# A change to a kernel

A Trainium2 kernel in raw Bass. Each change is traced through the code before it is run; then its result is given, and at the end why.

## The inputs

From the reference program:

~~~python
D_MODEL = 1024
BATCH = 1
SEQ = 256
DEPTH = 1
DEC_BATCH = 1
DEC_SEQ = 64
PAST_LEN = 256
CHUNK = 64
QBLOCK = 128
RMS_EPS = 1e-6
SSM_GROUPS = 32
SSM_GROUP_CH = 16
SSM_WIDTH = SSM_GROUPS * SSM_GROUP_CH
SSM_STATE = 64
DT_MIN = 0.001
DT_MAX = 0.1
MLA_HEADS = 8
QK_NOPE = 64
QK_ROPE = 32
QK_HEAD = QK_NOPE + QK_ROPE
V_HEAD = 64
Q_LORA = 384
KV_LORA = 256
ROPE_BASE = 10000.0
MLA_WIDTH = MLA_HEADS * V_HEAD
MEM_TOKENS = 256
MEM_HEADS = 4
MEM_HEAD = 128
MEM_WIDTH = MEM_HEADS * MEM_HEAD
N_BRANCHES = 3
IN_WIDTH = SSM_WIDTH + Q_LORA + KV_LORA + QK_ROPE + MEM_WIDTH + N_BRANCHES * D_MODEL
N_EXPERT_GROUPS = 4
EXPERTS_PER_GROUP = 8
N_EXPERTS = N_EXPERT_GROUPS * EXPERTS_PER_GROUP
TOP_K_IN_GROUP = 2
EXPERT_FF = 256
kernel_name = "hybrid_s5_mla_memxattn_hiermoe_stream_step"
~~~

The reference program's inputs, by name, type and shape:

~~~text
x_prompt: float32 [1, 256, 1024]
x_sample: float32 [1, 64, 1024]
cache_mla_ckv: float32 [1, 1, 256, 256]
cache_mla_kpe: float32 [1, 1, 256, 32]
cache_ssm_re: float32 [1, 1, 32, 64]
cache_ssm_im: float32 [1, 1, 32, 64]
cache_mem_k: float32 [1, 1, 256, 4, 128]
cache_mem_v: float32 [1, 1, 256, 4, 128]
mem_prompt: float32 [1, 256, 1024]
g_attn: float32 [1, 1024]
w_in: float32 [1, 1024, 4768]
ssm_a_re: float32 [1, 32, 64]
ssm_a_im: float32 [1, 32, 64]
ssm_log_dt: float32 [1, 32]
ssm_b_re: float32 [1, 32, 64, 16]
ssm_b_im: float32 [1, 32, 64, 16]
ssm_c_re: float32 [1, 32, 16, 64]
ssm_c_im: float32 [1, 32, 16, 64]
ssm_d: float32 [1, 512]
w_glu: float32 [1, 512, 2048]
g_qlat: float32 [1, 384]
w_uq: float32 [1, 384, 768]
g_kvlat: float32 [1, 256]
w_ukv: float32 [1, 256, 1024]
g_qn: float32 [1, 96]
g_kn: float32 [1, 96]
w_o_mla: float32 [1, 512, 1024]
g_mem: float32 [1, 1024]
w_mem_kv: float32 [1, 1024, 1024]
g_mqn: float32 [1, 128]
g_mkn: float32 [1, 128]
w_o_mem: float32 [1, 512, 1024]
w_out: float32 [1, 1024, 1024]
g_ffn: float32 [1, 1024]
w_rg: float32 [1, 1024, 4]
b_rg: float32 [1, 4]
w_re: float32 [1, 1024, 32]
b_re: float32 [1, 4, 8]
w_e1: float32 [1, 32, 1024, 256]
w_e3: float32 [1, 32, 1024, 256]
w_e2: float32 [1, 32, 256, 1024]
~~~

## The kernel

This version passes the check below. Parts that the changes do not touch are left out, as marked.

~~~python
import math
from contextlib import ExitStack
import numpy as np
import concourse.bass as bass
from concourse import mybir
F32 = mybir.dt.float32
I32 = mybir.dt.int32
ALU = mybir.AluOpType
ACT = mybir.ActivationFunctionType
AX = mybir.AxisListType
D = 1024
KD = D // 128
SEQ, DEC, PAST, MEMT = 256, 64, 256, 256
TOK = SEQ + DEC
TILES = [(0, 128), (128, 128), (256, 64)]
NT = len(TILES)
# ... lines 17 to 26 left out
NG, EPG = 4, 8
NE, FF = NG * EPG, 256
B = 32
PAIRS, TEAM = NE // 2, 128 // B
TEAMS = NE // TEAM
# ... lines 32 to 36 left out
UPS, DOWNS = 7, 6
# ... lines 38 to 44 left out
def layout(parts):
    at, out = 0, {}
# ... lines 47 to 102 left out
KQ_UNITS = [("k", j, half) for j in range(5) for half in (0, 1)] + [("q", t, half) for t in range(NT) for half in (0, 1)]
# ... lines 104 to 184 left out
    for src in (1, 0):
# ... lines 186 to 231 left out
LAST_WOUT = [("wout", 2, 0), ("wout", 2, 1), ("wout", 0, 2)]
SUMS = [(2, (0, 1)), (0, (0,)), (0, (1,)), (1, (0,)), (1, (1,))]
ADDS = sum(len(cs) for _, cs in SUMS)
# ... lines 235 to 243 stand in the diff
def emptier(unit):
    if unit[0] in ("mem", "mla"):
        return "act"
    return "dve" if unit[0].startswith("out") else "act"
def units_in_order():
    out = [(("xT", t, g), ("dve", "act")[g]) for t in range(NT) for g in range(2)]
    out += [(("u", 0), "act"), ("par", "act")] + [(("u", m), "act") for m in range(1, 4)]
# ... lines 251 to 277 left out
NORM_HEADS = {"x": 1, "m": 1, "ql": 1, "ck": 1, "qm": MH, "mk": MH, "kq": 4, "f": 1}
# ... lines 279 to 286 left out
class Steps:
    def __init__(self, eng, own):
        self.eng, self.own, self.count = eng, own, {}
    def mark(self, ins, sem=None, by=1):
        sem = self.own if sem is None else sem
        ins.then_inc(sem, by)
        self.count[sem] = self.count.get(sem, 0) + by
        return sem, self.count[sem]
# ... lines 295 to 297 left out
def build(nc, a, o, scratch):
    ctx = ExitStack()
    with ctx:
# ... lines 301 to 313 left out
        (X,), _ = place(at0, ("X", [128, NT, D]))
        (cst, halves), at2 = place(at1, ("cst", [128, NCONST]), ("halves", [128, 4]))
        (sums, rstd, means), at3 = place(at2, ("sums", [128, len(NORMS), 4]), ("rstd", [128, len(NORMS), 4]), ("means", [128, len(NORMS), 4]))
        (hid, hidT, WG, tmp, rid_ov), _ = place(at2, ("hid", [128, 2, 128]), ("hidT", [128, 2, 128]), ("WG", [128, TOK]), ("tmp", [128, NT, 128]),
                                          ("rid_ov", [128, 2, NT]))
# ... lines 319 to 334 left out
        (yb, xg, S, Sg, xT), at_routes = place(at5, ("yb", [128, 2, D // 2]), ("xg", [128, D]), ("S", [128, NT, 128]), ("Sg", [128, NT, 128]),
                                               ("xT", [128, KD, 128]))
        (wr, brow, lg, r8, i8, ex4, prod, gf), at7 = place(
            at6, ("wr", [128, KD, NG + NE]), ("brow", [128, NG + NE]), ("lg", [128, NT, 40]), ("r8", [128, 4, NT, 8]),
            ("i8", [128, 2, NT, 8], mybir.dt.uint32), ("ex4", [128, 3, NT, NG]), ("prod", [128, NT, EPG, NG]), ("gf", [128, KD]))
# ... lines 340 to 358 left out
        (trig, wB, wC, rotA, rotB, hS, tab0), at12 = place(
            at11, ("trig", [128, 2, GP, BASE]), ("wB", [128, 2, 4, 128]), ("wC", [128, 2, 4, 128]),
            ("rotA", [128, 2, TOK]), ("rotB", [128, 2, TOK]), ("hS", [128, STATES, 2, TOK]), ("tab0", [128, 2, TOK]))
        tabs = (tab0, tab1)
        (finrow,), _ = place(at11, ("finrow", [GP, 4, 128]))
        (hT, oTmem, oTmla), at13 = place(at12, ("hT", [128, KD, TOK]), ("oTmem", [128, 4, TOK]), ("oTmla", [128, 4, TOK]))
        (gsmall,), _ = place(at12 + size(hT.shape) + size(oTmem.shape), ("gsmall", [128, QL + KVL + 2 * QK + 2 * MD]))
        late = max(at13, at8 + 4 * 16384 + 5 * 8192)
# ... lines 367 to 372 stand in the diff
        def crossed(t):
            return (crossed0, crossed1)[t // 2][:, t % 2, :]
        (s5raw, dtraw), _ = place(late + 10240, ("s5raw", [GP, 5, 128]), ("dtraw", [GP, 2]))
        E13, E2 = [None] * UPS, [None] * DOWNS
        at = at8
        for kind, n in (("up", 0), ("up", 1), ("down", 0), ("down", 1), ("up", 2), ("up", 3), ("down", 2), ("down", 3), ("down", 4)):
            if kind == "up":
                (E13[n],), at = place(at, (f"E13_{n}", [128, 2, KD, FF]))
            else:
                (E2[n],), at = place(at, (f"E2_{n}", [128, 2, D]))
        (E2[5], E13[4], E13[5], E13[6]), at15 = place(late, ("E2_5", [128, 2, D]), *[(f"E13_{n}", [128, 2, KD, FF]) for n in (4, 5, 6)])
        PS = ctx.enter_context(nc.psum_tensor("PS", [128, 8, 512], F32))
        BU, YB, FIRST_ROWS = 5, 7, 5
        LAST_RANKS = len(UNITS) % RING
        def const(name, rows_=128):
            x, y = CONST[name] if name in CONST else EARLY[name]
            return (cst if name in CONST else early)[0:rows_, x:y]
        ident = const("ident")
# ... lines 391 to 396 left out
        names = """x0_loaded x1_loaded x2_loaded x_again gx_loaded params_loaded ident_loaded const_loaded early_loaded warm_ready gains_loaded mem_loaded s5_loaded cache_loaded
            gffn_loaded router_loaded psum_full emptied_act emptied_dve sums_ready rstd_ready h_ready mem_ready
            s5_raw_ready s5_scaled s5_mag_ready s5_reduced s5_sin_ready s5_den s5_rden s5_padded s5_angles s5_trig turn_tables
            bu_full bu_free h_state y_full y_skipped y_square y_inner y_tanh z_ready finals_copied finals_full
            finals_out ql_ready ck_ready qm_ready mk_ready scores_max shares_ready kq_ready gcol_ready gcol_loaded merged h2_ready
# ... lines 402 to 408 stand in the diff
        down_loaded = [sem(f"down_loaded{i}") for i in range(DOWNS)]
        def bank(key):
# ... lines 411 to 452 left out
        e13_src = [a["w_e1"][0].rearrange("e (p k) n -> p e k n", k=KD), a["w_e3"][0].rearrange("e (p k) n -> p e k n", k=KD)]
# ... lines 454 to 457 left out
        def _(sp):
            st = Steps(sp, None)
            stored = []
            def store(dst, src):
                stored.append(st.mark(sp.dma_start(dst, src), s["stored"], 16))
# ... lines 463 to 467 left out
            for t, (f, n) in enumerate(TILES):
                src = xp[f:f + n, :] if t < 2 else xs
                sp.dma_start(X0[0:n, t, :], src).then_inc(s[f"x{t}_loaded"], 16)
# ... lines 471 to 483 left out
            sp.dma_start(memT[:, 0:4, :].rearrange("p k n -> p (k n)"),
                         a["g_mem"][0].partition_broadcast(128)).then_inc(s["mem_loaded"], 16)
# ... lines 486 to 496 left out
            for dst, name in ((g_ql, "g_qlat"), (g_kv, "g_kvlat"), (g_qn, "g_qn"), (g_kn, "g_kn"), (g_mq, "g_mqn"), (g_mk, "g_mkn")):
                sp.dma_start(dst, a[name][0].partition_broadcast(128)).then_inc(s["gains_loaded"], 16)
# ... lines 499 to 518 left out
            for t, (f, n) in enumerate(TILES):
                sp.wait_ge(s["ck_ready"], t + 1)
                j = KEY_OF_TILE[t]
                store(o["ckv_p"][f:f + n, :] if t < 2 else o["ckv_s"], ckv[0:n, j, 0:KVL])
                store(o["kpe_p"][f:f + n, :] if t < 2 else o["kpe_s"], ckv[0:n, j, KVL:])
# ... lines 524 to 526 left out
            for t, (f, n) in enumerate(TILES):
                sp.dma_start(X[0:n, t, :], xp[f:f + n, :] if t < 2 else xs).then_inc(s["x_again"], 16)
            sp.wait_ge(s["h_state"], GP)
            sp.dma_start(grow[:], a["g_ffn"][0].partition_broadcast(128)).then_inc(s["gffn_loaded"], 16)
            sp.wait_ge(s["finals_out"], 1)
# ... lines 532 to 538 stand in the diff
                for j0, j1 in ((0, 2),) if e < NE - 1 else ((0, 1), (1, 2)):
                    sp.dma_start(E2[e % DOWNS][:, j0:j1, :], e2_src[:, e, j0:j1, :])                        .then_inc(down_loaded[e % DOWNS] if j0 == 0 else s["last_down_loaded"], 16)
            def done(key):
# ... lines 542 to 552 stand in the diff
            load_chunk(CHUNK_NO["glu1"])
            load_up(1)
            load_down(1)
            load_chunk(CHUNK_NO["glu2"])
            st.after(stored[-1])
            load_up(2)
            load_up(3)
            load_chunk(CHUNK_NO["wout0"])
            done(("outB", KD - 1))
            load_down(2)
            load_chunk(CHUNK_NO["wout1"])
            load_chunk(CHUNK_NO["wout2"])
            load_down(3)
            load_down(4)
            sp.wait_ge(s["merged"], KD)
            load_down(5)
# ... lines 569 to 589 stand in the diff
                sp.wait_ge(s["y_mm"], PAIRS)
                with sp.Fori(0, OV_TEAMS) as i:
                    sp.wait_ge(s["ov_done"], i + 1)
                    for b in range(TEAM):
                        e = sp.value_load(ovi[0:1, bass.ds(TEAM * i + b, 1)], min_val=0, max_val=NE - 1)
                        for n in range(2):
                            sp.dma_start(E13[b][:, n, :, :], e13_src[n][:, bass.ds(e, 1), :, :].rearrange("p e k n -> p (e k) n"))\
# ... lines 597 to 608 stand in the diff
            mm = nc.tensor.matmul
            def begin(key):
                n = UNIT_NO[key]
# ... lines 612 to 693 left out
            def s5_turn(q):
# ... lines 695 to 701 left out
                mm(PS[:, BU + 1, 0:TOK], wB[x:x + 32, 1, t, :], crossed(t)[x:x + 32], start=True, stop=True).then_inc(s["bu_full"], 1)
# ... lines 703 to 720 left out
            def attention(kind, units, step, m):
# ... lines 722 to 731 left out
                    if step == "S":
                        for x in range(nh):
                            for c in range(parts):
# ... lines 735 to 737 left out
                                else:
                                    k0 = 0 if t < 2 else 256
# ... lines 740 to 742 left out
                    elif step == "PT":
                        pe.wait_ge(s["shares_ready"], unit0 + m + 1)
                        at = 0
# ... lines 746 to 751 left out
                    else:
                        emptied((kind, "PT", m))
                        across_ = 1 if mem_ else 2
                        for i in range(heads // across_):
                            for b, rows_ in enumerate(kb):
                                for r in range(across_):
                                    c, x = divmod(across_ * i + r, nh)
                                    h = h0 + across_ * i + r
                                    at = 128 * (x * len(kb) + b) + n * c
# ... lines 761 to 785 left out
            def latents_up(m):
                what, j, half = KQ_UNITS[m]
# ... lines 788 to 795 left out
            def heads_transposed(m):
                what, j, half = KQ_UNITS[m]
# ... lines 798 to 856 left out
            def first_ranks():
                pe.wait_ge(s["onehot_ready"], 1)
                pe.wait_ge(s["const_loaded"], 16)
                mm(PS[:, YB, 0:NE], const("upper"), both[:, 0, :], start=True, stop=True).then_inc(s["rank_full"], 1)
            def next_ranks():
                pe.wait_ge(s["onehot_ready"], 2)
                mm(PS[:, YB, NE:2 * NE], const("upper"), both[:, 1, :], start=True, stop=False)
                mm(PS[:, YB, NE:2 * NE], const("ones"), both[:, 0, :], start=False, stop=True).then_inc(s["rank_full"], 1)
                for t in range(NT - 1):
                    mm(PS[:, LAST_RANKS, 0:2 * NE], const("ones"), both[:, t:t + 1, :].broadcast_to([128, 2, NE]), start=(t == 0), stop=False)
            def last_ranks():
                pe.wait_ge(s["onehot_ready"], NT)
                mm(PS[:, LAST_RANKS, 0:NE], const("upper", DEC), both[0:DEC, 2, :], start=False, stop=False)
                mm(PS[:, LAST_RANKS, NE:2 * NE], const("ones", DEC), both[0:DEC, 2, :], start=False, stop=True).then_inc(s["rank_full"], 1)
# ... lines 871 to 917 left out
            pe.wait_ge(s["emptied_dve"], sum(1 for _, w in UNITS if w == "dve"))
# ... lines 919 to 927 left out
            def weight_transposes(full):
                for t, (f, n) in enumerate(TILES):
                    ins = nc.tensor.transpose(PS[:, 7, f:f + n], Sg[0:n, t, :], ident[0:n, 0:n])
                ins.then_inc(full, 1)
            def spread(g):
                pe.wait_ge(s["gated"], g + 1)
                if g > 0:
                    pe.wait_ge(s["sum_added"], added_by(len(SUMS) * (g - 1) + 3))
                weight_transposes(s["weights_full"])
# ... lines 937 to 955 stand in the diff
                    for j in range(2):
                        r = 64 * n + B * j
                        ins = mm(PS[r:r + B, 2 + par, 0:FF], xT[:, k, place_ + B * n:place_ + B * n + B],
                                 E13[slot][:, :, k, 128 * j:128 * j + 128], start=(k == 0), stop=(k == KD - 1))
                return ins
            def hid_transpose(p):
                par = p % 2
# ... lines 963 to 965 left out
                nc.tensor.transpose(PS[:, 4, 0:128], hid[:, par, :], ident).then_inc(s["ht_full"], 1)
            def down(p):
                for e in (2 * p, 2 * p + 1):
                    pe.wait_ge(down_loaded[e % DOWNS], 16 * (e // DOWNS + 1))
                pe.wait_ge(s["ht_ready"], p + 1)
                if p > 0:
                    pe.wait_ge(s["y_dve"], p)
                    pe.wait_ge(s["y_act"], p)
                second = (s["last_down_loaded"], 16) if p == PAIRS - 1 else None
                down_products([(2 * p + n) % DOWNS for n in range(2)], p % 2, second).then_inc(s["y_mm"], 1)
            def down_products(slots, par, second=None):
                for j in range(2):
                    if j == 1 and second is not None:
                        pe.wait_ge(*second)
                    for c in range(2):
                        for n, slot in enumerate(slots):
                            r = 64 * c + B * n
                            ins = mm(PS[r:r + B, 5, :], hidT[:, par, 64 * n + B * j:64 * n + B * j + B],
                                     E2[slot][:, j, 512 * c:512 * c + 512], start=(j == 0), stop=(j == 1))
                return ins
            def sum_products(n):
                t, cs = SUMS[n % len(SUMS)]
                f, rows_ = TILES[t]
                for c in cs:
                    r = 64 * c if len(cs) > 1 else 0
                    ins = mm(PS[r:r + rows_, sum_bank(n), :], WG[:, f:f + rows_], yb[:, c, :], start=True, stop=True)
                return ins
            def add_team(g, ns):
                for n in ns:
                    m = len(SUMS) * g + n
                    if n == 0:
                        pe.wait_ge(s["weights_ready"], g + 1)
                        pe.wait_ge(s["y_dve"], 2 * g + 2)
# ... lines 999 to 1013 stand in the diff
                    choose(p // 2 + 1)
                hid_transpose(p)
                if p > 0 and p % 2 == 0:
                    add_team(p // 2 - 1, range(3, len(SUMS)))
                elif p % 2 == 1 and p < PAIRS - 1:
# ... lines 1019 to 1028 stand in the diff
                    rows_done(0, s["ov_rows_full"])
                    pe.wait_ge(s["ov_rows_ready"], 2 * i + 2)
                    row_transposes(s["ov_xt_full"])
# ... lines 1032 to 1035 left out
                    for h in range(2):
# ... lines 1037 to 1040 left out
                        nc.tensor.transpose(PS[:, 4, 0:128], hid[:, h, :], ident).then_inc(s["ov_ht_full"], 1)
# ... lines 1042 to 1044 left out
                        down_products([2 * h, 2 * h + 1], h).then_inc(s["ov_y_mm"], 1)
                    pe.wait_ge(s["ov_weights_ready"], i + 1)
                    pe.wait_ge(s["ov_y_dve"], 2 * i + 2)
                    for n in range(len(SUMS)):
                        if n >= 2:
                            pe.wait_ge(s["ov_added"], ADDS * i + added_by(n - 2))
                        sum_products(n).then_inc(s["ov_sum_full"], 1)
        @block.scalar
        def _(act):
            st = Steps(act, s["act_step"])
            fn = nc.scalar.activation
# ... lines 1056 to 1078 left out
            for t, (f, n) in enumerate(TILES):
                act.wait_ge(s[f"x{t}_loaded"], 16)
# ... lines 1081 to 1090 left out
            def s5_functions():
                act.wait_ge(s["s5_scaled"], 1)
                fn(s5tmp[:, 2, :], s5tmp[:, 0, :], ACT.Exp).then_inc(s["s5_mag_ready"], 1)
                act.wait_ge(s["s5_reduced"], 1)
                fn(s5tmp[:, 5, :], s5tmp[:, 4, :], ACT.Sin).then_inc(s["s5_sin_ready"], 1)
                fn(s5tmp[:, 6, :], s5tmp[:, 4, :], ACT.Sin, scale=0.5).then_inc(s["s5_sin_ready"], 1)
# ... lines 1097 to 1172 left out
            def query_latents(t):
                f, n = TILES[t]
                if t == 0:
                    act.wait_ge(s["stored"], 16 * 10)
# ... lines 1177 to 1180 left out
            def latents_up(m):
                what, j, half = KQ_UNITS[m]
# ... lines 1183 to 1200 left out
            def heads_transposed(m):
                what, j, half = KQ_UNITS[m]
# ... lines 1203 to 1212 left out
            def y_squared(t):
# ... lines 1214 to 1216 left out
                fn(gelu[:, t % 2, :], uT[:, t, :], ACT.Square).then_inc(s["y_square"], 1)
            def y_tanh(t):
                act.wait_ge(s["y_inner"], t + 1)
                fn(gelu[:, t % 2, :], gelu[:, t % 2, :], ACT.Tanh, scale=math.sqrt(2 / math.pi)).then_inc(s["y_tanh"], 1)
            run = {"mkT": memory_keys, "qmT": memory_queries, "qlT": query_latents, "ckT": key_latents, "kq": latents_up,
                   "kqT": heads_transposed, "s5T": s5_operand, "finals": last_states, "z0": y_squared, "z2": y_tanh}
            for kind, *which in MIDDLE:
# ... lines 1224 to 1227 left out
                elif kind.startswith("gate"):
                    if (kind, which[0]) == ("gateA", 0):
                        act.wait_ge(s["stored"], 16 * 10)
# ... lines 1231 to 1245 left out
            fn(ex4[:, 1], ex4[:, 0], ACT.Exp).then_inc(s["logits_exp"], 1)
            act.wait_ge(s["logits_in"], 2)
            fn(rs[:, 5, :], rs[:, 4, :], ACT.Exp).then_inc(s["logits_exp"], 1)
            def copies(g, full, dst, ready, *after, banks=0):
                for h in range(2):
# ... lines 1251 to 1253 left out
                    fn(dst[:, 512 * h:512 * h + 512], PS[:, banks + h, :], ACT.Copy).then_inc(ready, 1)
            xT_flat = xT[:].rearrange("p k n -> p (k n)")
            def row_copies(g):
                copies(g, s["rows_full"], xg, s["rows_ready"], *([(s["xt_full"], 2 * g)] if g > 0 else []),
                       banks=0 if g > 0 else FIRST_ROWS)
            def x_copies(g):
                copies(g, s["xt_full"], xT_flat, s["xt_ready"], *([(s["ab_full"], 2 * g)] if g > 0 else []))
            def weight_copy(g):
                act.wait_ge(s["weights_full"], g + 1)
# ... lines 1263 to 1268 stand in the diff
                if p >= 2:
                    act.wait_ge(s["ht_full"], p - 1)
                fn(hid[:, par, :], PS[:, 2 + par, 0:128], ACT.Tanh, scale=0.5).then_inc(s["tanh_ready"], 1)
            def y_copy(p):
# ... lines 1273 to 1279 stand in the diff
                gate(p)
                if p % 2 == 0:
                    weight_copy(p // 2)
                elif p < PAIRS - 1:
                    row_copies(p // 2 + 1)
# ... lines 1285 to 1290 stand in the diff
                    act.wait_ge(s["ov_rows_full"], 2 * i + 2)
                    for h in range(2):
                        fn(xg[:, 512 * h:512 * h + 512], PS[:, h, :], ACT.Copy).then_inc(s["ov_rows_ready"], 1)
                    act.wait_ge(s["ov_xt_full"], 2 * i + 2)
                    for h in range(2):
                        fn(xT_flat[:, 512 * h:512 * h + 512], PS[:, h, :], ACT.Copy).then_inc(s["ov_xt_ready"], 1)
                    act.wait_ge(s["ov_weights_full"], i + 1)
                    fn(WG[:], PS[:, 7, 0:TOK], ACT.Copy).then_inc(s["ov_weights_ready"], 1)
                    for h in range(2):
                        act.wait_ge(s["ov_ab"], 2 * i + h + 1)
                        fn(hid[:, h, :], PS[:, 2 + h, 0:128], ACT.Tanh, scale=0.5).then_inc(s["ov_tanh"], 1)
        @block.vector
        def _(dve):
            st = Steps(dve, s["dve_step"])
# ... lines 1305 to 1308 left out
            def link(ins, sem_=None):
                st.after(st.mark(ins, sem_))
# ... lines 1311 to 1331 left out
                st.mark(V_.tensor_tensor(hT[:, 0:4, f:f + n], src, gx[:, 0:4, None].broadcast_to([128, 4, n]), ALU.mult), s["emptied_dve"])
# ... lines 1333 to 1355 left out
            while n < BASE:
# ... lines 1357 to 1359 left out
                c0, s0 = cosT[:, :, 0:n], sinT[:, :, 0:n]
# ... lines 1361 to 1422 left out
            def attention(kind, units, step, m):
                unit0 = 0 if kind == "mem" else len(MEM_UNITS)
                def shares(m):
# ... lines 1426 to 1431 left out
                    V_.tensor_tensor(p, p, w[:, 2, 0:nh, None].broadcast_to([128, nh, nk]), ALU.mult).then_inc(s["shares_ready"], 1)
                if step == "PT" and m == len(units) - 1:
                    shares(m)
                if step == "S":
# ... lines 1436 to 1443 left out
                    if kind == "mla" and t < 2:
                        mask = const(f"mask{t}")[0:n, None, :].broadcast_to([n, nh, nk])
                        link(V_.scalar_tensor_tensor(heads, heads, SCALE_MLA, mask, ALU.mult, ALU.add))
                        V_.tensor_reduce(w[:, 0, 0:nh], heads, AX.X, ALU.max, negate=True).then_inc(s["scores_max"], 1)
# ... lines 1448 to 1468 left out
            def heads_up(m):
                what, j, half = KQ_UNITS[m]
# ... lines 1471 to 1488 left out
                    link(V_.scalar_tensor_tensor(mergedT[:, d, :], mergedT[:, d, :], 1.0, src, ALU.add, ALU.mult), s["emptied_dve"])
# ... lines 1490 to 1492 left out
                    link(V_.scalar_tensor_tensor(m, gateB[:, d, :], 1.0, src, ALU.add, ALU.mult), s["emptied_dve"])
# ... lines 1494 to 1527 left out
                link(V_.scalar_tensor_tensor(m, gsig[:, d % 2, :], 1.0, src, ALU.add, ALU.mult), s["emptied_dve"])
# ... lines 1529 to 1535 left out
            dve.wait_ge(s["router_loaded"], 16 * 5)
            V_.tensor_tensor(wr[:], wr[:], gf[:, :, None].broadcast_to([128, KD, NG + NE]), ALU.mult).then_inc(s["router_ready"], 1)
            link(V_.memset(lg[:], NEG))
            link(V_.memset(ovf[:], float(NE - 1)))
            def residual(g, t):
                n = TILES[t][1]
                d0, nd = DGROUPS[g]
                src = full(("wout", g, t))
                for r, part in column_parts(n, 128 * nd):
                    x = X[0:n, t, 128 * d0 + part.start:128 * d0 + part.stop]
                    st.mark(V_.scalar_tensor_tensor(x, src[r:r + n, 0:part.stop - part.start], 0.5, x, ALU.mult, ALU.add),
                            s["emptied_dve"] if part.stop == 128 * nd else None)
            def normed(t, cols=slice(0, D)):
                n = TILES[t][1]
                scaled_rows(h2[0:n, t, cols], X[0:n, t, cols], norm(("f", t)), grow[0:n, cols], s["h2_ready"])
# ... lines 1551 to 1557 stand in the diff
            rank2, j2, ex2, pos2, home = (rs[:, x:x + 2, :] for x in (12, 14, 16, 18, 6))
            at_home = home[:, :, :, None]
            def in_group(ts):
# ... lines 1561 to 1575 stand in the diff
                    at_ = st.mark(V_.max(r8[:, 2, t, :], r8[:, 1, t, :]))
                st.after(at_)
                for t in tiles:
                    at_ = st.mark(V_.max_index(i8[:, 1, t, :], r8[:, 2, t, :], r8[:, 1, t, :]))
                st.after(at_)
            def experts(ts):
                nt = ts.stop - ts.start
                link(V_.tensor_copy(ek2[:, :, ts], i8[:, 1, ts, 0:2].rearrange("p t k -> p k t")))
                link(V_.scalar_tensor_tensor(ek2[:, :, ts], rs[:, 0:1, ts].broadcast_to([128, 2, nt]), float(EPG), ek2[:, :, ts], ALU.mult, ALU.add))
                link(V_.tensor_tensor(Ek[:, 0:2, ts], const("iota")[:, None, None, 0:NE].broadcast_to([128, 2, nt, NE]),
                                      ek2[:, :, ts, None].broadcast_to([128, 2, nt, NE]), ALU.is_equal))
                V_.tensor_tensor(Ek[:, 2, ts], Ek[:, 0, ts], Ek[:, 1, ts], ALU.add).then_inc(s["onehot_ready"], 1)
# ... lines 1588 to 1591 left out
            def homes(ts, ranks):
                dve.wait_ge(s["rank_full"], ts.stop)
# ... lines 1594 to 1611 left out
            def choose(x, tiles):
                for t in tiles:
                    at_ = st.mark(first_places(t, x))
# ... lines 1615 to 1620 left out
            def weigh(x):
                for k in range(2):
                    for t in range(NT):
                        at_ = st.mark(gated_places(k, t, x))
# ... lines 1625 to 1641 left out
            residual(0, 2)
            experts(only[1])
            homes(only[1], PS[:, YB, NE:2 * NE])
# ... lines 1645 to 1651 stand in the diff
            st.mark(V_.tensor_reduce(rs[:, 8, :], ex4[:, 1], AX.X, ALU.add))
            normed(2, slice(0, 512))
            homes(only[2], PS[:, LAST_RANKS, 0:NE])
            normed(2, slice(512, D))
# ... lines 1656 to 1690 left out
            dve.sem_inc(s["ov_done"], 1)
# ... lines 1692 to 1694 left out
            def hidden_products(par, half, n, ready):
                h, ab = hid[:, par, :], PS[:, 2 + par, :]
                V_.scalar_tensor_tensor(h, h, 1.0, ab[:, 0:128], ALU.add, ALU.mult).then_inc(half, 1)
                dve.wait_ge(half, n + 1)
                V_.tensor_tensor(h, h, ab[:, 128:256], ALU.mult).then_inc(ready, 1)
            def hid_copy(p):
                par = p % 2
                dve.wait_ge(s["ht_full"], p + 1)
                if p >= 2:
                    dve.wait_ge(s["y_mm"], p - 1)
                V_.tensor_copy(hidT[:, par, :], PS[:, 4, 0:128]).then_inc(s["ht_ready"], 1)
            def y_copy(p):
# ... lines 1707 to 1713 stand in the diff
                dve.wait_ge(s["gated"], g)
                x = ridg[:, :, :, g:g + 1]
                choose(x, range(NT))
                weigh(x)
            def sums_of(n):
                t, cs = SUMS[n % len(SUMS)]
                rows_ = TILES[t][1]
                for c in cs:
                    r = 64 * c if len(cs) > 1 else 0
                    x = X[0:rows_, t, 512 * c:512 * c + 512]
                    yield V_.tensor_tensor(x, x, PS[r:r + rows_, sum_bank(n), :], ALU.add)
            def add_team(g, ns):
                for n in ns:
                    m = len(SUMS) * g + n
                    dve.wait_ge(s["sum_full"], m + 1)
                    for ins in sums_of(m):
                        ins.then_inc(s["sum_added"], 1)
            for p in range(PAIRS):
                if p % 2 == 1 and p < PAIRS - 1:
                    next_team(p // 2 + 1)
                hidden(p)
                if p > 0 and p % 2 == 0:
                    add_team(p // 2 - 1, range(3))
                hid_copy(p)
                if p > 0 and p % 2 == 0:
                    add_team(p // 2 - 1, range(3, len(SUMS)))
# ... lines 1740 to 1748 stand in the diff
                    for t in range(NT):
                        first_places(t, x).then_inc(s["ov_step"], 1)
                    dve.wait_ge(s["ov_step"], OV_STEPS * i + 3)
                    for t in range(NT):
                        all_places(t, x).then_inc(s["ov_chosen"], 1)
                    for k in range(2):
                        for t in range(NT):
                            gated_places(k, t, x).then_inc(s["ov_step"], 1)
                    dve.wait_ge(s["ov_step"], OV_STEPS * i + 9)
                    all_gated().then_inc(s["ov_gated"], 1)
                    V_.tensor_scalar(rid_ov[:], rid_ov[:], 128.0, None, ALU.subtract).then_inc(s["ov_step"], 1)
                    for h in range(2):
# ... lines 1761 to 1763 left out
                        V_.tensor_copy(hidT[:, h, :], PS[:, 4, 0:128]).then_inc(s["ov_ht_ready"], 1)
                        dve.wait_ge(s["ov_y_mm"], 2 * i + h + 1)
                        V_.tensor_copy(yb[64 * h:64 * h + 64, 0, :], PS[0:64, 5, :]).then_inc(s["ov_step"], 1)
                        V_.tensor_copy(yb[64 * h:64 * h + 64, 1, :], PS[64:128, 5, :]).then_inc(s["ov_y_dve"], 1)
                    dve.wait_ge(s["ov_step"], OV_STEPS * i + OV_STEPS)
                    dve.wait_ge(s["ov_y_dve"], 2 * i + 2)
                    for n in range(len(SUMS)):
                        dve.wait_ge(s["ov_sum_full"], len(SUMS) * i + n + 1)
                        for ins in sums_of(n):
                            ins.then_inc(s["ov_added"], 1)
                    dve.wait_ge(s["ov_added"], ADDS * i + ADDS)
                    dve.sem_inc(s["ov_done"], 1)
        @block.gpsimd
        def _(pool):
            st = Steps(pool, s["pool_step"])
            g_ = nc.gpsimd
            def link(ins, sem_=None):
                st.after(st.mark(ins, sem_))
            def norms(first, last):
                for n in range(first, last):
                    key = NORMS[n]
                    rows_, heads = norm_rows(key), NORM_HEADS[key[0]]
# ... lines 1786 to 1793 left out
            pool.wait_ge(*emptied_at(UNIT_NO["par"]))
            tt, ts = g_.tensor_tensor, g_.tensor_scalar
# ... lines 1796 to 1801 left out
            c1 = 6.28125
# ... lines 1803 to 1845 left out
            def turn_tables(q):
# ... lines 1847 to 1859 left out
                g_.tensor_copy(T[:, :, SEQ:TOK], T[:, :, 0:DEC]).then_inc(s["turn_tables"], 1)
# ... lines 1861 to 1894 left out
~~~

## The check

Each version is built for the chip and then run in the instruction-level simulator with its race detector on. The run must end, and the outputs must be finite and agree with the reference within bounds. A version can fail by a data race, a semaphore race, a deadlock, NaN or inf, wrong values, a read of memory that it has not written, or a refusal by the build. The simulator fills memory that was never written with NaN and refuses most reads of bytes that still belong to an earlier tile.

## Change 1, to the kernel above

~~~diff
--- before.py
+++ after.py
@@ -235,9 +235,11 @@
 OV_STEPS = 3 + 6 + 1 + 2
 def added_by(n):
     return ADDS * (n // len(SUMS)) + sum(len(cs) for _, cs in SUMS[:n % len(SUMS) + 1])
-LAST_SUMS = len(SUMS) * (TEAMS - 1)
 def sum_bank(m):
-    return (6, 7, 0, 1, 2)[m - LAST_SUMS] if m >= LAST_SUMS else 6 + m % len(SUMS) % 2
+    return 6 + m % len(SUMS) % 2
+LAST_TILES = (2, 0, 1)
+LAST_BANKS = {(2, 0): (6, 0), (2, 1): (6, 64), (0, 0): (7, 0), (0, 1): (0, 0), (1, 0): (1, 0), (1, 1): (2, 0)}
+LAST_K = 6
 MIDDLE = middle()
 NOT_UNITS = ("turn_in", "turn_scan", "turn_back", "norm_qm", "norm_mk", "norm_kq", "norm_ql", "norm_ck",
              "z0", "z1", "z2", "z3", "last_y", "finals")
@@ -367,6 +369,7 @@
         (uT, gelu, mtmp, mergedT, *W), at14 = place(late, ("uT", [128, 4, TOK]), ("gelu", [128, 2, TOK]), ("mtmp", [128, 2, TOK]),
                                                     ("mergedT", [128, KD, TOK]), *[(f"W{i}", [128, WSLOT]) for i in range(WSLOTS)])
         gsig = gelu
+        last_rows, last_weights = xg[:, 0:512], xg[0:64, 512:512 + TOK]
         (crossed0,), crossed_end = place(at4 + size(bbar.shape) + size(btmp.shape), ("crossed0", [128, 2, TOK]))
         (crossed1,), _ = place(late + size(uT.shape) + size(gelu.shape), ("crossed1", [128, 2, TOK]))
         assert crossed_end <= at4 + 10240
@@ -402,7 +405,7 @@
             router_ready logits_in logits_exp onehot_ready rank_full chosen ov_ready gated rows_full rows_ready weights_full weights_ready xt_full xt_ready
             ab_full tanh_ready hid_ready ht_full ht_ready y_mm y_dve y_act sum_full sum_added
             ov_w ov_chosen ov_gated ov_rows_full ov_rows_ready ov_weights_full ov_weights_ready ov_xt_full ov_xt_ready ov_ab ov_tanh ov_hid ov_ht_full ov_ht_ready ov_y_mm ov_y_dve ov_sum_full
-            ov_added ov_step ov_done stored pe_passed act_step dve_step pool_step dve_moe ov_half last_up_loaded last_down_loaded first_half rest0_loaded rest1_loaded""".split()
+            ov_added ov_step ov_done stored pe_passed act_step dve_step pool_step dve_moe ov_half last_up_loaded last_down_loaded weights_moved last_y last_full last_act last_dve""".split()
         s = {n: sem(n) for n in names}
         chunk_loaded = [sem(f"chunk_loaded{i}") for i in range(WSLOTS)]
         up_loaded = [sem(f"up_loaded{i}") for i in range(UPS)]
@@ -532,7 +535,7 @@
             for n, name in enumerate(("sre_p", "sim_p", "sre_s", "sim_s")):
                 store(o[name], finrow[:, n, :])
             def load_up(e):
-                for k0, k1 in ((0, KD),) if e < NE - 1 else ((0, KD // 2), (KD // 2, KD)):
+                for k0, k1 in ((0, KD),) if e < NE - 1 else ((0, LAST_K), (LAST_K, KD)):
                     for n in range(2):
                         sp.dma_start(E13[e % UPS][:, n, k0:k1, :], e13_src[n][:, e, k0:k1, :])                            .then_inc(up_loaded[e % UPS] if k0 == 0 else s["last_up_loaded"], 16)
             def load_down(e):
@@ -542,11 +545,11 @@
                 sp.wait_ge(s["psum_full"], UNIT_NO[key] + 1)
             load_chunk(CHUNK_NO["glu0"])
             sp.wait_ge(s["y_skipped"], 4)
-            sp.dma_start(wr[:, :, NE:], a["w_rg"][0].rearrange("(p k) n -> p k n", k=KD)).then_inc(s["router_loaded"], 16)
-            sp.dma_start(wr[:, :, 0:NE], a["w_re"][0].rearrange("(p k) n -> p k n", k=KD)).then_inc(s["router_loaded"], 16)
+            sp.dma_start(wr[:, :, 0:NG], a["w_rg"][0].rearrange("(p k) n -> p k n", k=KD)).then_inc(s["router_loaded"], 16)
+            sp.dma_start(wr[:, :, NG:], a["w_re"][0].rearrange("(p k) n -> p k n", k=KD)).then_inc(s["router_loaded"], 16)
             sp.dma_start(gf[:], a["g_ffn"][0].rearrange("(p k) -> p k", k=KD)).then_inc(s["router_loaded"], 16)
-            sp.dma_start(brow[:, NE:], a["b_rg"][0].partition_broadcast(128)).then_inc(s["router_loaded"], 16)
-            sp.dma_start(brow[:, 0:NE], a["b_re"][0].rearrange("g e -> (g e)").partition_broadcast(128)).then_inc(s["router_loaded"], 16)
+            sp.dma_start(brow[:, 0:NG], a["b_rg"][0].partition_broadcast(128)).then_inc(s["router_loaded"], 16)
+            sp.dma_start(brow[:, NG:], a["b_re"][0].rearrange("g e -> (g e)").partition_broadcast(128)).then_inc(s["router_loaded"], 16)
             done(("mla", "O", len(MLA_UNITS) - 1))
             load_up(0)
             load_down(0)
@@ -569,21 +572,19 @@
             done(LAST_WOUT[NT - 1])
             for e in range(4, UPS):
                 load_up(e)
-            for k0 in (0, KD // 2):
-                sp.wait_ge(s["first_half"] if k0 == 0 else s["ab_full"], 1)
-                for e in range(2):
-                    for n in range(2):
-                        sp.dma_start(E13[e][:, n, k0:k0 + KD // 2, :], e13_src[n][:, e + UPS, k0:k0 + KD // 2, :])\
-                            .then_inc(up_loaded[e] if k0 == 0 else s[f"rest{e}_loaded"], 16)
             for p in range(PAIRS):
-                if p > 0 and 2 * p + UPS < NE:
+                ups, downs = (range(2 * p + n, min(2 * p + 2 + n, NE)) for n in (UPS, DOWNS))
+                if ups:
                     sp.wait_ge(s["ab_full"], p + 1)
-                    for e in range(2 * p, min(2 * p + 2, NE - UPS)):
-                        load_up(e + UPS)
-                if 2 * p + DOWNS < NE:
+                for e in ups:
+                    if e != NE - 2:
+                        load_up(e)
+                if downs:
                     sp.wait_ge(s["y_mm"], p + 1)
-                    for e in range(2 * p, min(2 * p + 2, NE - DOWNS)):
-                        load_down(e + DOWNS)
+                for e in downs:
+                    load_down(e)
+                if NE - 2 in ups:
+                    load_up(NE - 2)
             sp.wait_ge(s["ov_ready"], 2)
             teams = sp.value_load(ovi[0:1, OV_TEAMS * TEAM:], min_val=0, max_val=OV_TEAMS)
             with sp.If(teams > 0):
@@ -597,12 +598,12 @@
                                 .then_inc(s["ov_w"], 16)
                         sp.dma_start(E2[b][:], e2_src[:, bass.ds(e, 1), :, :].rearrange("p e k n -> p (e k) n")).then_inc(s["ov_w"], 16)
                 sp.wait_ge(s["ov_done"], OV_TEAMS + 1)
-            for n, (t, cs) in enumerate(SUMS):
+            for i, t in enumerate(LAST_TILES):
                 f, rows_ = TILES[t]
-                sp.wait_ge(s["sum_added"], added_by(len(SUMS) * (TEAMS - 1) + n))
                 dst = o["y_p"][f:f + rows_, :] if t < 2 else o["y_s"]
-                c0, c1 = 512 * cs[0], 512 * cs[-1] + 512
-                store(dst[:, c0:c1], X[0:rows_, t, c0:c1])
+                for c, by in enumerate(("last_act", "last_dve")):
+                    sp.wait_ge(s[by], i + 1)
+                    store(dst[:, 512 * c:512 * c + 512], X[0:rows_, t, 512 * c:512 * c + 512])
             st.after(stored[-1])
         @block.tensor
         def _(pe):
@@ -937,19 +938,15 @@
             def up(p):
                 for e in (2 * p, 2 * p + 1):
                     pe.wait_ge(up_loaded[e % UPS], 32 * (e // UPS + 1))
-                    if UPS <= e < UPS + 2:
-                        pe.wait_ge(s[f"rest{e - UPS}_loaded"], 32)
                 pe.wait_ge(s["xt_ready"], 2 * (p // 2) + 1)
                 if p >= 2:
                     pe.wait_ge(s["hid_ready"], p - 1)
                 for k in range(KD):
                     if k == 4:
                         pe.wait_ge(s["xt_ready"], 2 * (p // 2) + 2)
-                        if p == PAIRS - 1:
-                            pe.wait_ge(s["last_up_loaded"], 32)
+                    if (p, k) == (PAIRS - 1, LAST_K):
+                        pe.wait_ge(s["last_up_loaded"], 32)
                     ins = up_products(k, [(2 * p + n) % UPS for n in range(2)], 64 * (p % 2), p % 2)
-                    if (p, k) == (0, KD // 2 - 1):
-                        ins.then_inc(s["first_half"], 1)
                 ins.then_inc(s["ab_full"], 1)
             def up_products(k, slots, place_, par):
                 for n, slot in enumerate(slots):
@@ -999,15 +996,42 @@
                         pe.wait_ge(s["y_act"], 2 * g + 2)
                         if g > 0:
                             pe.wait_ge(s["sum_added"], ADDS * g)
-                    if n >= 2 and m < LAST_SUMS:
+                    if n >= 2:
                         pe.wait_ge(s["sum_added"], added_by(m - 2))
                     sum_products(m).then_inc(s["sum_full"], 1)
+            def last_place(t, c):
+                bank_, r = LAST_BANKS[t, c]
+                return PS[r:r + TILES[t][1], bank_, :]
+            def rows_so_far():
+                pe.wait_ge(s["sum_added"], ADDS * (TEAMS - 1))
+                pe.wait_ge(s["weights_ready"], TEAMS)
+                for t in LAST_TILES:
+                    n = TILES[t][1]
+                    mm(last_place(t, 0), ident[0:n, 0:n], X[0:n, t, 0:512], start=True, stop=False)
+            def add_last_but_one(t, c):
+                f, n = TILES[t]
+                mm(last_place(t, c), WG[0:64, f:f + n], yb[0:64, c, :], start=(c == 1), stop=False)
+            def add_last():
+                pe.wait_ge(s["weights_moved"], 1)
+                pe.wait_ge(s["last_y"], 2)
+                for t in LAST_TILES:
+                    f, n = TILES[t]
+                    for c, weights in enumerate((last_weights[:, f:f + n], WG[64:128, f:f + n])):
+                        mm(last_place(t, c), weights, last_rows[64 * c:64 * c + 64, :], start=False, stop=True).then_inc(s["last_full"], 1)
             x_transposes(0)
             for p in range(PAIRS):
                 if p == PAIRS - 1:
                     pe.wait_ge(s["ov_ready"], 2)
                     teams = pe.value_load(ovi[0:1, OV_TEAMS * TEAM:], min_val=0, max_val=OV_TEAMS)
+                    rows_so_far()
+                    pe.wait_ge(s["y_dve"], PAIRS - 1)
+                    pe.wait_ge(s["y_act"], PAIRS - 1)
+                    for t in LAST_TILES[0:2]:
+                        for c in range(2):
+                            add_last_but_one(t, c)
                 up(p)
+                if p == PAIRS - 1:
+                    add_last_but_one(LAST_TILES[2], 0)
                 if p > 0 and p % 2 == 0:
                     add_team(p // 2 - 1, range(3))
                 elif p % 2 == 1 and p < PAIRS - 1:
@@ -1019,10 +1043,13 @@
                     x_transposes(p // 2 + 1)
                 if p % 2 == 0:
                     spread(p // 2)
+                if p == PAIRS - 1:
+                    add_last_but_one(LAST_TILES[2], 1)
                 down(p)
-            add_team(TEAMS - 1, range(len(SUMS)))
+            add_last()
             with pe.If(teams > 0):
-                pe.wait_ge(s["sum_added"], ADDS * TEAMS)
+                pe.wait_ge(s["last_act"], NT)
+                pe.wait_ge(s["last_dve"], NT)
                 with pe.Fori(0, OV_TEAMS) as i:
                     pe.wait_ge(s["ov_chosen"], NT * i + NT)
                     pe.sem_inc(s["pe_passed"], 1)
@@ -1263,6 +1290,8 @@
                 if g > 0:
                     act.wait_ge(s["sum_full"], len(SUMS) * g)
                 fn(WG[:], PS[:, 7, 0:TOK], ACT.Copy).then_inc(s["weights_ready"], 1)
+                if g == TEAMS - 1:
+                    fn(last_weights, PS[64:128, 7, 0:TOK], ACT.Copy).then_inc(s["weights_moved"], 1)
             def gate(p):
                 par = p % 2
                 act.wait_ge(s["ab_full"], p + 1)
@@ -1273,7 +1302,10 @@
                 act.wait_ge(s["y_mm"], p + 1)
                 if p >= 2 and p % 2 == 0:
                     act.wait_ge(s["sum_full"], len(SUMS) * (p // 2))
-                fn(yb[64 * (p % 2):64 * (p % 2) + 64, 1, :], PS[64:128, 5, :], ACT.Copy).then_inc(s["y_act"], 1)
+                if p == PAIRS - 1:
+                    fn(last_rows[:, 256:512], PS[:, 5, 256:512], ACT.Copy).then_inc(s["last_y"], 1)
+                else:
+                    fn(yb[64 * (p % 2):64 * (p % 2) + 64, 1, :], PS[64:128, 5, :], ACT.Copy).then_inc(s["y_act"], 1)
             row_copies(0)
             x_copies(0)
             for p in range(PAIRS):
@@ -1285,6 +1317,11 @@
                     x_copies(p // 2 + 1)
                 y_copy(p)
             act.wait_ge(s["ov_ready"], 2)
+            for i, t in enumerate(LAST_TILES):
+                bank_, r = LAST_BANKS[t, 0]
+                n = TILES[t][1]
+                act.wait_ge(s["last_full"], 2 * i + 2)
+                fn(X[0:n, t, 0:512], PS[r:r + n, bank_, :], ACT.Copy).then_inc(s["last_act"], 1)
             teams = act.value_load(ovi[0:1, OV_TEAMS * TEAM:], min_val=0, max_val=OV_TEAMS)
             with act.If(teams > 0):
                 with act.Fori(0, OV_TEAMS) as i:
@@ -1551,7 +1588,8 @@
             def logits(t):
                 n = TILES[t][1]
                 src, r = full(("route", t)), norm(("f", t))
-                link(V_.scalar_tensor_tensor(lg[0:n, t, 0:NE + NG], src[0:n, 0:NE + NG], r, brow[0:n], ALU.mult, ALU.add), s["emptied_dve"])
+                st.mark(V_.scalar_tensor_tensor(lg[0:n, t, 0:NG], src[0:n, 0:NG], r, brow[0:n, 0:NG], ALU.mult, ALU.add))
+                link(V_.scalar_tensor_tensor(lg[0:n, t, 8:40], src[0:n, NG:NG + NE], r, brow[0:n, NG:], ALU.mult, ALU.add), s["emptied_dve"])
             rid, gates = rs[:, 20:22, :], rs[:, 22:24, :]
             n_, nb, incl, excl = cnt[:, 0], cnt[:, 1], cnt[:, 2], cnt[:, 3]
             ek2 = rs[:, 1:3, :]
@@ -1561,15 +1599,15 @@
                 tiles = range(ts.start, ts.stop)
                 nt = len(tiles)
                 for t in tiles:
-                    at_ = st.mark(V_.max(r8[:, 0, t, :], lg[:, t, NE:]))
+                    at_ = st.mark(V_.max(r8[:, 0, t, :], lg[:, t, 0:8]))
                 st.after(at_)
                 for t in tiles:
-                    at_ = st.mark(V_.max_index(i8[:, 0, t, :], r8[:, 0, t, :], lg[:, t, NE:]))
+                    at_ = st.mark(V_.max_index(i8[:, 0, t, :], r8[:, 0, t, :], lg[:, t, 0:8]))
                 st.after(at_)
                 link(V_.tensor_copy(rs[:, 0, ts], i8[:, 0, ts, 0]))
                 link(V_.tensor_tensor(ex4[:, 2, ts], const("iota")[:, None, 0:NG].broadcast_to([128, nt, NG]),
                                       rs[:, 0, ts, None].broadcast_to([128, nt, NG]), ALU.is_equal))
-                link(V_.tensor_tensor(prod[:, ts], lg[:, ts, 0:NE].rearrange("p t (g e) -> p t e g", g=NG),
+                link(V_.tensor_tensor(prod[:, ts], lg[:, ts, 8:40].rearrange("p t (g e) -> p t e g", g=NG),
                                       ex4[:, 2, ts, None, :].broadcast_to([128, nt, EPG, NG]), ALU.mult))
                 link(V_.tensor_reduce(r8[:, 1, ts], prod[:, ts], AX.X, ALU.add))
                 for t in tiles:
@@ -1645,7 +1683,7 @@
             logits(2)
             in_group(only[2])
             experts(only[2])
-            V_.tensor_tensor(ex4[:, 0], lg[:, :, NE:NE + NG], r8[:, 0, :, 0:1].broadcast_to([128, NT, NG]), ALU.subtract)\
+            V_.tensor_tensor(ex4[:, 0], lg[:, :, 0:NG], r8[:, 0, :, 0:1].broadcast_to([128, NT, NG]), ALU.subtract)\
                 .then_inc(s["logits_in"], 1)
             V_.tensor_tensor(rs[:, 4, :], r8[:, 2, :, 1], r8[:, 2, :, 0], ALU.subtract).then_inc(s["logits_in"], 1)
             dve.wait_ge(s["logits_exp"], 1)
@@ -1707,7 +1745,10 @@
                 dve.wait_ge(s["y_mm"], p + 1)
                 if p >= 2 and p % 2 == 0:
                     dve.wait_ge(s["sum_full"], len(SUMS) * (p // 2))
-                V_.tensor_copy(yb[64 * (p % 2):64 * (p % 2) + 64, 0, :], PS[0:64, 5, :]).then_inc(s["y_dve"], 1)
+                if p == PAIRS - 1:
+                    V_.tensor_copy(last_rows[:, 0:256], PS[:, 5, 0:256]).then_inc(s["last_y"], 1)
+                else:
+                    V_.tensor_copy(yb[64 * (p % 2):64 * (p % 2) + 64, 0, :], PS[0:64, 5, :]).then_inc(s["y_dve"], 1)
             def next_team(g):
                 dve.wait_ge(s["rows_full"], 2 * g)
                 dve.wait_ge(s["weights_full"], g)
@@ -1740,9 +1781,14 @@
                 y_copy(p)
             dve.wait_ge(s["ov_ready"], 2)
             teams = dve.value_load(ovi[0:1, OV_TEAMS * TEAM:], min_val=0, max_val=OV_TEAMS)
-            add_team(TEAMS - 1, range(len(SUMS)))
+            for i, t in enumerate(LAST_TILES):
+                bank_, r = LAST_BANKS[t, 1]
+                n = TILES[t][1]
+                dve.wait_ge(s["last_full"], 2 * i + 2)
+                V_.tensor_tensor(X[0:n, t, 512:D], X[0:n, t, 512:D], PS[r:r + n, bank_, :], ALU.add).then_inc(s["last_dve"], 1)
             with dve.If(teams > 0):
-                dve.wait_ge(s["sum_added"], ADDS * TEAMS)
+                dve.wait_ge(s["last_act"], NT)
+                dve.wait_ge(s["last_dve"], NT)
                 with dve.Fori(0, OV_TEAMS) as i:
                     dve.wait_ge(s["ov_done"], i + 1)
                     x = rid_ov[:, :, :, None]
~~~

### Trace

1. The diff, hunk by hunk.
- `sum_bank` is always 6 or 7. `LAST_TILES`, `LAST_BANKS` and `LAST_K` are new.
- `last_rows` is `xg[:, 0:512]`, and `last_weights` is `xg[0:64, 512:832]`.
- Semaphores: `first_half` and `rest*_loaded` go. `weights_moved`, `last_y`, `last_full`, `last_act` and `last_dve` come.
- SP: expert 31 is split at k = 6, the router columns are reordered (`wr`, `brow`), the load loop is rewritten, and the final stores wait on `last_act`/`last_dve`.
- PE: `up` loses its rest waits. `rows_so_far`, `add_last_but_one` and `add_last` write banks 6, 7, 0, 1, 2.
- ACT: a second copy out of bank 7, a split `y_copy(15)`, and final copies into `X`.
- DVE: `lg` has groups at 0:4 and experts at 8:40, a split `y_copy(15)`, and final adds.

2. Load loop, with UPS = 7, DOWNS = 6, NE = 32, PAIRS = 16.
- p = 0: ups are 7, 8 after `ab_full` 1, into slots 0, 1 that pair 0 has read. Downs are 6, 7 after `y_mm` 1.
- p = 5: ups 17, 18 go to slots 3, 4, last held by 10, 11 of pair 5; `ab_full` 6 covers them.
- p = 11: ups are 29, 30. Expert 29 loads, then downs 28, 29 after `y_mm` 12, then 30 into slot 2, whose holder 23 belongs to pair 11.
- p = 12: up 31 goes to slot 3 after `ab_full` 13 (holder 24, pair 12). Downs are 30, 31.
- p = 13: both ranges are empty.
Slot 2 holds 2, 9, 16, 23, 30, so five loads of 32 give 160. `up(15)` asks for 32 * (30 // 7 + 1) = 160. Slot 3 also reaches 160, with `last_up_loaded` 32 before k = 6. Nothing before `down(11)` needs expert 30, so waiting for `y_mm` 12 makes no cycle.

3. Does removing `rest0_loaded` leave expert 7 half loaded? `load_up(7)` now puts all its 32 on `up_loaded[0]`, and `up` waits for 64 there. Closed by that count.

4. Router columns. Groups are now `wr[:, :, 0:NG]`, and logits read `src[0:n, 0:NG]` and `src[0:n, NG:NG + NE]` with matching `brow` slices. `lg` is 40 wide; columns 4:8 keep the NEG of `memset(lg[:], NEG)`, so `V_.max` over 0:8 sees four real values. The route matmul is not printed in full; the shape of `wr` is unchanged.

5. Is the first logits write, only marked on `dve_step`, finished before `max` reads it? The link waits on the second write's `emptied_dve`. VectorE is a strict FIFO by the Trainium skill's PSUM page, and the second vector op lies between and is waited for. `residual` likewise puts `emptied_dve` on the last column part alone. No fault is shown here.

6. Who last used `xg`? `row_copies(7)` writes it at p = 13, PE transposes it, and `x_copies(7)` waits on `xt_full`. ACT's `last_weights` copy comes at p = 14, after those waits. `last_rows` is written after `y_mm` 16. The bytes are free in both cases. ACT moving partitions 64:128 to 0:64 has the form of the older `yb` copy.

7. Bank 7 at the last team. ACT's `weight_copy(7)`, at p = 14, runs:
`fn(WG[:], PS[:, 7, 0:TOK], ACT.Copy).then_inc(s["weights_ready"], 1)`
then `fn(last_weights, PS[64:128, 7, 0:TOK], ACT.Copy).then_inc(s["weights_moved"], 1)`.
The first raises `weights_ready` to 8 while the second has yet to read bank 7. On PE at p = 15, `rows_so_far` waits for `sum_added` 42 and `weights_ready` 8. It then writes tile 2 to bank 6, and tile 0 to `LAST_BANKS[0, 0]` = (7, 0): all 128 partitions, 512 columns, start=True.

8. Does any other wait order the second copy before that write?
- `down(14)` waits for `y_act` 14, which is `y_copy(13)`, ahead of `weight_copy(7)` on ACT.
- `ht_ready` 15 needs `tanh_ready` 15 from `gate(14)`, also ahead of `weight_copy(7)`.
- `sum_added` 42 comes from DVE's team 6, whose products PE issued before `spread(7)`.
- `ov_ready` 2 concerns routing; its printed uses name no bank 7 copy, and its increments are in left-out lines. That it could follow a p = 14 ACT copy is not shown.
- `y_act` 15, which does follow the second copy, is waited for after `rows_so_far()`.
- `weights_moved` is waited for only in `add_last`.
So the read of `PS[64:128, 7, 0:320]` and the PE write of the same words are unordered. In time `down(14)` probably hides it, but no semaphore does.

9. Bank 5 in `y_copy(15)`. ACT waits `y_mm` 16 and reads `PS[:, 5, 256:512]`; DVE waits `y_mm` 16 and reads `PS[:, 5, 0:256]`. Before, they had partitions 64:128 and 0:64. Now both take all four quadrants of one bank, released by the same increment. The Trainium skill's PSUM page counts two engines in one bank and quadrant as a collision, reads against reads and disjoint columns included. No wait separates them; this is a second bank conflict.

10. Accumulation. c = 0 starts with identity times `X` and then adds team rows; c = 1 starts at `add_last_but_one`. Bank 6 holds (2,0) in rows 0:64 and (2,1) in 64:128, so the zero regions are separate quadrants. Bank 2 for (1,1) is written after `hid_transpose(14)` and `up(15)`, whose waits cover pair 14's readers. `add_last` pairs `last_weights` with `last_rows[0:64]` and `WG[64:128]` with `last_rows[64:128]`, matching r = 64c + B*n. The values are right if the timing holds.

11. Final waits. `last_full` rises by six, and the readers wait 2, 4, 6 for both halves of each tile. SP waits i + 1 on each. The overflow branch waits NT on both. No cycle appears.

12. Weighing. Arithmetic, loads and counts agree, so the values would probably come out right. Two orderings are missing: bank 7 between ACT's second copy and PE's identity product, which comes first, and the shared read of bank 5. A detector working from semaphores should report the bank 7 pair. The forecast is a data race.

Verdict before the run: it fails with a data race (chance of passing: 10 in 100).

### Result

The version failed with a data race.

~~~text
PsumBankConflict: PSUM bank conflict (core 0): PE WRITE(PS) and the earlier Activation READ(PS) both use PSUM bank 7, partitions 64-95, and nothing orders them: the earlier instruction is Activation instruction #416 and engine PE is only synchronized with Activation instructions through #415.
Prior Instruction I-4350 : ACT Activation out=[dt.float32@xg_84_set+512:[[1024, 64], [1, 320]]] in=[dt.float32@PS_set+265728:[[4096, 64], [1, 320]], 0, 1, 0] func=ActivationFunctionType.Copy  update:S[weights_moved]++1
Current Instruction I-3230 :  PE Matmult out=[dt.float32@PS_set+3584:[[4096, 128], [1, 512]]] in=[dt.float32@X_51_set:[[3072, 128], [1, 512]], dt.float32@cst_52_set:[[529, 128], [1, 128]]] start_tensor_calc=True stop_tensor_calc=False tile_size=(128, 128) tile_position=(0, 0) 
~~~

## Trying a fix

Steps 7 and 8 found it: Activation #416 is the `weights_moved` copy, reading bank 7 from partition 64; `weights_ready` covers only #415, so nothing keeps PE's 128-row identity product from overtaking it. `rows_so_far` must wait for `weights_moved`. Step 9's shared bank 5 needs a split by partitions.

~~~diff
--- before.py
+++ after.py
@@ -1006,4 +1006,5 @@
                 pe.wait_ge(s["sum_added"], ADDS * (TEAMS - 1))
                 pe.wait_ge(s["weights_ready"], TEAMS)
+                pe.wait_ge(s["weights_moved"], 1)
                 for t in LAST_TILES:
                     n = TILES[t][1]
@@ -1304,5 +1305,5 @@
                     act.wait_ge(s["sum_full"], len(SUMS) * (p // 2))
                 if p == PAIRS - 1:
-                    fn(last_rows[:, 256:512], PS[:, 5, 256:512], ACT.Copy).then_inc(s["last_y"], 1)
+                    fn(last_rows[64:128, :], PS[64:128, 5, :], ACT.Copy).then_inc(s["last_y"], 1)
                 else:
                     fn(yb[64 * (p % 2):64 * (p % 2) + 64, 1, :], PS[64:128, 5, :], ACT.Copy).then_inc(s["y_act"], 1)
@@ -1747,5 +1748,5 @@
                     dve.wait_ge(s["sum_full"], len(SUMS) * (p // 2))
                 if p == PAIRS - 1:
-                    V_.tensor_copy(last_rows[:, 0:256], PS[:, 5, 0:256]).then_inc(s["last_y"], 1)
+                    V_.tensor_copy(last_rows[0:64, :], PS[0:64, 5, :]).then_inc(s["last_y"], 1)
                 else:
                     V_.tensor_copy(yb[64 * (p % 2):64 * (p % 2) + 64, 0, :], PS[0:64, 5, :]).then_inc(s["y_dve"], 1)
~~~

The new wait puts bank 7's second reader before the identity product. ACT reaches that copy after `spread(7)`, which PE issues at p = 14, so no cycle appears. The bank 5 copies now use separate quadrants, fill the same 128 by 512 elements and still raise `last_y` to 2. The remaining risk is a hidden ordering fault in the final banks or in the left-out route product; the printed waits cover banks 0, 1, 2 and 6. Chance of passing: 86 in 100.

The patched version passed the check.

The pass confirms that the patched version meets the check, not which hunk was needed, and it was not run on a chip. The patch cures the fault. The bank 5 hunks are not proven, as no run tested them alone; they give up the change's column split. The new wait also holds tile 2's product in bank 6. It could stand just before tile 0's. The later `weights_moved` wait in `add_last` is now redundant.

## Why change 1 failed

The deciding rule comes from the Trainium skill's PSUM page: two engines in one bank and quadrant at once collide, so the next writer must follow every reader. Before the change `weight_copy` read the bank once, and its one increment spoke for that read; the two `y_copy` reads of bank 5 kept to separate quadrants. By that page an overlap on a chip brings an error, and wrong data for the reader. At p = 14 PE's other work likely separates them in time.

The trace in hindsight. The forecast was right. Step 7 decided it, and step 8 closed the other orderings, leaving those behind `ov_ready` open because its increments are in left-out lines. The message settles that doubt: PE was synchronized only through #415.

Step 9's second conflict, two engines reading bank 5 after `y_mm` 16, was not reported; the run stopped at the bank 7 pair. The patched version does not have it: ACT and DVE now read separate partition halves. Whether the check would have objected is not run. Step 4 rested on an unprinted route matmul; the pass speaks for it, as the patched version leaves the router lines alone.

To carry over. When a second read of a PSUM bank is added behind a copy that already signals, check that some wait or chain of waits orders the next writer of the quadrants it reads after that second read; the first copy's increment does not cover it.
